# A change to a kernel

A Trainium2 kernel in Tile. Each change is traced through the code before it is run; then its result is given, and at the end why.

## The inputs

From the reference program:

~~~python
D_MODEL = 2048
BATCH = 1
SEQ = 256
DEPTH = 1
PLE_DIM = 256
N_HEADS = 16
HEAD_DIM = 128
D_ATTN = N_HEADS * HEAD_DIM
D_RNN = ((4 * D_MODEL // 3 + 255) // 256) * 256
N_RNN_BLOCKS = 16
RNN_BLOCK = D_RNN // N_RNN_BLOCKS
CONV_WIDTH = 4
LRU_C = 8.0
D_FF = ((8 * D_MODEL + 3 * 256 - 1) // (3 * 256)) * 256
Q_BLOCK = 128
EPS = 1e-6
IN_WIDTHS = (D_RNN, D_RNN, D_ATTN, D_ATTN, D_ATTN, D_MODEL, D_MODEL)
D_IN = sum(IN_WIDTHS)
IN_SPLIT_POINTS = tuple(int(v) for v in np.cumsum(IN_WIDTHS)[:-1])
DEPTH_2 = 2
D_MIX = D_MODEL
A_HEADS = 4
A_HEAD_DIM = 128
A_QK_HALF = A_HEAD_DIM // 2
D_A = A_HEADS * A_HEAD_DIM
B_HEADS = 8
B_HEAD_DIM = 128
D_B = B_HEADS * B_HEAD_DIM
DILATED_PATTERNS = ((128, 1), (512, 4), (2048, 16))
D_C = D_MIX - D_A - D_B
CONV_WIDTH_2 = 31
BLOCK = 128
N_BUCKETS = 32
MAX_DISTANCE = 2048
N_ATTN_HEADS = A_HEADS + B_HEADS
ALPHA = (2 * DEPTH_2) ** 0.25
BETA = (8 * DEPTH_2) ** -0.25
EPS_2 = 1e-5
D_IN_2 = sum(IN_SIZES)
def setup_inputs(seed=0):
    out = dict(first_inputs(seed))
    for name, value in second_inputs(seed + 1).items():
        if name != "x":
            out[name + "_2"] = value
    return out
def setup_inputs(seed=0):
    import zlib
    import numpy as np
    out = dict(_drawn_inputs(seed))
    spreads = {}
    factors = {'g_mix': 5.259,
     'b_rg_a': 8.0,
     'b_rg_x': 8.0,
     'q_gain': 8.0,
     'k_gain': 8.0,
     'g_ffn': 4.262,
     'g_ple': 27.907,
     'diff_lambda_2': 6.755,
     'diff_head_gain_2': 43.367,
     'conv_b_2': 8.0,
     'conv_ln_g_2': 41.856,
     'conv_ln_b_2': 38.124}
    for name, (base, spread) in spreads.items():
        noise = np.random.default_rng([zlib.crc32(name.encode()), seed]).standard_normal(out[name].shape)
        drawn = base * np.exp(spread * noise) if base else spread * noise
        out[name] = __import__('jax').numpy.asarray(drawn.astype(out[name].dtype))
    for name, factor in factors.items():
        out[name] = (out[name] * factor).astype(out[name].dtype)
    return out
~~~

## The kernel

This version passes the check below. Parts that the changes do not touch are left out, as marked.

~~~python
import math
from collections import deque
from contextlib import ExitStack
import numpy as np
import concourse.bass as bass
from concourse import mybir
from concourse._compat import with_exitstack
F32 = mybir.dt.float32
F32R = mybir.dt.float32r
AF = mybir.ActivationFunctionType
OP = mybir.AluOpType
AX = mybir.AxisListType
T = 256
D = 2048
KD = D // 128
D_RNN = 2816
KR = D_RNN // 128
RNN_BLOCK = 176
H1 = 16
D_FF = 5632
KF = D_FF // 128
EPS = 1e-6
EPS_2 = 1e-5
LRU_C = 8.0
DEPTH_2 = 2
A_H, B_H = 4, 8
TAPS = 31
ALPHA = (2 * DEPTH_2) ** 0.25
N_BUCKETS = 32
MAX_DISTANCE = 2048
NEG = -1e30
G = 8
LA = 3
N_CHUNKS = 7852
NT = -(-N_CHUNKS // G)
COL_XR, COL_GR, COL_Q, COL_K, COL_V, COL_GA, COL_GB = 0, 22, 44, 60, 76, 92, 108
C2_AQ, C2_AK, C2_AV, C2_AG = 0, 4, 8, 12
C2_BQ, C2_BK, C2_BV, C2_BG = 16, 24, 32, 40
C2_CU, C2_CGLU, C2_CG = 48, 52, 56
VW = 512
VEC = {}
def _vec_layout():
    at = 0
    for name, n in (
        ("g_mix", KD), ("conv_w", 4 * KR), ("conv_b", KR), ("b_rg_a", KR), ("b_rg_x", KR),
        ("lru_lambda", KR), ("q_gain", 1), ("k_gain", 1), ("g_ffn", KD), ("g_ple", KD),
        ("head_gain0", 1), ("head_gain1", 1), ("dw0", 4 * TAPS), ("dw1", 4 * TAPS),
        ("cb0", 4), ("cb1", 4), ("clg0", 4), ("clg1", 4), ("clb0", 4), ("clb1", 4),
        ("ln0", 2 * KD), ("ln1", 2 * KD), ("lam0", 256), ("lam1", 256),
    ):
        VEC[name] = (at, n)
        at += n
    return at
NV = _vec_layout()
def rg_span(m):
    lo = (m * 128) // RNN_BLOCK * RNN_BLOCK
    hi = min(((m * 128 + 127) // RNN_BLOCK + 1) * RNN_BLOCK, D_RNN)
    return range(lo // 128, (hi - 1) // 128 + 1)
@with_exitstack
def hybrid_kernel(ctx, tc, wst, xin, pin, vec, cst, relb, onehot, out, order):
    nc = tc.nc
    V, S, PE = nc.vector, nc.scalar, nc.tensor
    fix = ctx.enter_context(tc.tile_pool(name="fix", bufs=1))
    pool = ctx.enter_context(tc.tile_pool(name="pool", bufs=1))
    wp = ctx.enter_context(tc.tile_pool(name="wp", bufs=1))
    ps = ctx.enter_context(tc.tile_pool(name="ps", bufs=1, space=bass.MemoryType.PSUM))
    dram = ctx.enter_context(tc.tile_pool(name="dram", bufs=1, space=bass.MemoryType.DRAM))
    ctx.enter_context(tc.manual_schedule(engines={mybir.EngineType.PE}))
    SETS = {AF.Ln: "natural_log_exp_and_others", AF.Exp: "natural_log_exp_and_others",
            AF.Sigmoid: "sigmoid_and_others", AF.Tanh: "sigmoid_and_others",
            AF.Silu: "silu_and_others", AF.Sqrt: "sqrt_and_others",
            AF.Gelu_apprx_tanh: "gelu_apprx_tanh_and_others"}
    epoch = {"set": None, "ins": []}
    after = mybir.DependencyInfo(mybir.DependencyClass.NoSync, mybir.DependencyReason.DATA)
    def act(o, i, func, **kw):
        if func not in SETS:
            return S.activation(o, i, func, **kw)
        if SETS[func] != epoch["set"]:
            p = S.preload_act_table_set(SETS[func]).ins
            for q in epoch["ins"]:
                tc.add_manual_dep(p, q.name, after, reason="table order")
            epoch["set"], epoch["ins"] = SETS[func], [p]
        r = S.activation(o, i, func, **kw)
        tc.add_manual_dep(r.ins, epoch["ins"][0].name, after, reason="table order")
        epoch["ins"].append(r.ins)
        return r
    uid = [0]
    def nm(s):
        uid[0] += 1
        return f"{s}_{uid[0]}"
    def ct(dt=F32, cols=256):
        return pool.tile([128, cols], dt, name=nm("c"), tag="c", bufs=107)
    def wt(cols=384):
        return pool.tile([128, cols], F32, name=nm("w"), tag="w", bufs=11)
    def st(cols=2):
        return pool.tile([128, cols], F32, name=nm("s"), tag="s", bufs=24)
    def pm(cols=256):
        return ps.tile([128, cols], F32, name=nm("pm"), tag="mm", bufs=4)
    def pa(cols=512):
        return ps.tile([128, cols], F32, name=nm("pa"), tag="at", bufs=2)
    def pst(cols=512):
        return ps.tile([128, cols], F32, name=nm("pst"), tag="st", bufs=2)
    x = fix.tile([128, KD, T], F32, name="x")
    sv = fix.tile([128, NV], F32, name="sv")
    cs = fix.tile([128, 640], F32, name="cs")
    gm = fix.tile([128, KD], F32, name="gm")
# ... lines 107 to 110 left out
    onesD = fix.tile([128, 128], F32, name="onesD")
    ones5 = fix.tile([128, 128], F32, name="ones5")
    ones1 = fix.tile([128, 128], F32, name="ones1")
    negones = fix.tile([128, 128], F32, name="negones")
    e6 = fix.tile([128, 1], F32, name="e6")
    e5 = fix.tile([128, 1], F32, name="e5")
    one = fix.tile([128, 1], F32, name="one")
# ... lines 118 to 121 left out
    def vcol(name, j=0):
        at, n = VEC[name]
        assert j < n
        return sv[:, at + j:at + j + 1]
    hi_t, lo_t = {}, {}
    state = {"prep": LA + 1}
    def prep(t):
        raw = wp.tile([128, G * 128], F32, name=nm("raw"), tag="raw", bufs=LA + 2)
        nc.sync.dma_start(raw, wst[t])
        h = wp.tile([128, G * 128], F32R, name=nm("whi"), tag="whi", bufs=LA + 1)
        lo = wp.tile([128, G * 128], F32R, name=nm("wlo"), tag="wlo", bufs=LA + 1)
        n = 2 if t == 0 else 1
        for j in range(n):
            s = slice(j * G * 128 // n, (j + 1) * G * 128 // n)
            with tc.high_priority():
                act(h[:, s], raw[:, s], AF.Copy)
                V.tensor_tensor(lo[:, s], raw[:, s], h[:, s].bitcast(F32), op=OP.subtract)
        hi_t[t], lo_t[t] = h, lo
    def wnext(key, kr, mc, n=1):
        i = len(order)
        t, c = divmod(i, G)
        assert c + n <= G
        while state["prep"] <= min(t + LA, NT - 1):
            prep(state["prep"])
            state["prep"] += 1
        for j in range(n):
            order.append((key, kr, mc + j))
        for old in [o for o in hi_t if o < t]:
            del hi_t[old], lo_t[old]
        s = slice(c * 128, (c + n) * 128)
        return hi_t[t][:, s], lo_t[t][:, s]
    def mm3(o, w, a, first, last):
        wh, wl = w
        ah, al = a
        PE.matmul(o, wh, ah, start=first, stop=False)
        PE.matmul(o, wh, al, start=False, stop=False)
        PE.matmul(o, wl, ah, start=False, stop=last)
    sides = deque()
    def nothing():
        pass
    def side(n=1):
        for _ in range(n):
            if sides:
                sides.popleft()()
    def flush():
        while sides:
            sides.popleft()()
    def proj(key, mc, ops, krs=None, cols=256):
        o = pm(cols)
        krs = list(krs if krs is not None else range(len(ops)))
        for j, (kr, a) in enumerate(zip(krs, ops)):
            mm3(o, wnext(key, kr, mc), a, j == 0, j == len(ops) - 1)
        return o
    def proj4(keys, ops, cols=256, hooks={}):
        os = [pm(cols) for _ in keys]
        for kr, a in enumerate(ops):
            if kr in hooks:
                hooks[kr]()
            for o, (key, mc) in zip(os, keys):
                mm3(o, wnext(key, kr, mc), a, kr == 0, kr == len(ops) - 1)
        return os
    def vproj(key, mc, ops, scale_cols, sides_between=True):
        os = [pm(512) for _ in range(2)]
        for kr, (ah, al) in enumerate(ops):
            wh, wl = wnext(key, kr, mc, 4)
            first, last = kr == 0, kr == len(ops) - 1
            for b, o in enumerate(os):
                tb = slice(b * 128, (b + 1) * 128)
                PE.matmul(o, ah[:, tb], wh, start=first, stop=False)
                PE.matmul(o, ah[:, tb], wl, start=False, stop=False)
                PE.matmul(o, al[:, tb], wh, start=False, stop=last)
            if sides_between and kr % 4 == 3:
                side()
        v = []
        for b, o in enumerate(os):
            row = []
            for j in range(2):
                t = ct()
                src = o[:, j * 256:(j + 1) * 256]
                if scale_cols is None:
                    act(t, src, AF.Copy)
                else:
                    act(t, src, AF.Copy, scale=scale_cols[:, b:b + 1])
                row += [t[:, 0:128], t[:, 128:256]]
            v.append(row)
        return v
    def split(src):
        h, lo = ct(F32R), ct(F32R)
        act(h, src, AF.Copy)
        V.tensor_tensor(lo, src, h.bitcast(F32), op=OP.subtract)
        return h, lo
    def split_g(src, gcol):
        h, lo = ct(F32R), ct(F32R)
        act(h, src, AF.Copy, scale=gcol)
        V.scalar_tensor_tensor(lo, src, gcol, h.bitcast(F32), op0=OP.mult, op1=OP.subtract)
        return h, lo
    def rsqrt(ms, eps, mk):
        y0, s = mk(), mk()
        act(y0, ms, AF.Ln, bias=eps_t[eps])
        act(y0, y0, AF.Exp, scale=-0.5)
        epoch["ins"].append(act(s, y0, AF.Square).ins)
        V.scalar_tensor_tensor(s, ms, eps, s, op0=OP.add, op1=OP.mult)
        V.tensor_scalar(s, s, -0.5, 1.5, op0=OP.mult, op1=OP.add)
        V.tensor_tensor(y0, y0, s, op=OP.mult)
        return y0
    def add_sq(acc, src, first, E=V):
        if first:
            return act(acc, src, AF.Square)
        t = ct()
        r = act(t, src, AF.Square)
        E.tensor_tensor(acc, acc, t, op=OP.add)
        return r
    def rms_scale(acc):
        p = pst()
        PE.matmul(p[:, :256], onesD, acc, start=True, stop=True)
        return rsqrt(p[:, :256], EPS, ct)
    for t in range(KD // 2):
        if t <= LA:
            prep(t)
        nc.sync.dma_start(x[:, 2 * t:2 * t + 2], xin[:, 2 * t:2 * t + 2])
    ops, acc = [], ct()
    for k in range(KD):
        h, lo = ct(F32R), ct(F32R)
        V.tensor_scalar(h, x[:, k], gm[:, k:k + 1], None, op0=OP.mult)
        behind = V.scalar_tensor_tensor(lo, x[:, k], gm[:, k:k + 1], h.bitcast(F32), op0=OP.mult, op1=OP.subtract)
        ops.append((h, lo))
        with tc.high_priority():
            behind_s = add_sq(acc, x[:, k], k == 0, nc.gpsimd)
    rr = {}
    def late_loads():
        nc.sync.dma_start(sv, vec)
        nc.sync.dma_start(cs, cst[:, :640])
    def token_scale():
        rr["R"] = rms_scale(acc)
        pc = pst()
        for b in range(2):
            PE.matmul(pc[:, 2 * b:2 * b + 2], acc[:, b * 128:(b + 1) * 128], onesD[:, 0:2], start=True, stop=True)
        rr["Rc"] = rsqrt(pc[:, 0:4:2], EPS, st)
    first4 = proj4([("w_in", COL_XR), ("w_in", COL_GR), ("w_in", COL_XR + 1), ("w_in", COL_GR + 1)], ops,
                   hooks={3: late_loads, 13: token_scale})
    R, Rc = rr["R"], rr["Rc"]
    sp = pool.tile([128, KR], F32, name="sp")
    cneg = pool.tile([128, KR], F32, name="cneg")
    cpos = pool.tile([128, KR], F32, name="cpos")
# ... lines 266 to 270 left out
    qscale = pool.tile([128, 1], F32, name="qscale")
# ... lines 272 to 276 left out
    V.tensor_tensor(sp, sp, cpos, op=OP.add)
    V.tensor_scalar(cneg, sp, -LRU_C, None, op0=OP.mult)
    V.tensor_scalar(cpos, sp, LRU_C, None, op0=OP.mult)
    nlams, gcols = [], []
    for layer in range(DEPTH_2):
        lam_init = 0.8 - 0.6 * math.exp(-0.3 * layer)
        nlam, gcol = fix.tile([128, 1], F32, name=f"nlam{layer}"), fix.tile([128, 1], F32, name=f"gcol{layer}")
# ... lines 284 to 289 left out
        V.tensor_tensor(nlam, ls[:, 1:2], ls[:, 0:1], op=OP.subtract)
        V.tensor_scalar(nlam, nlam, -lam_init, None, op0=OP.add)
        V.tensor_scalar(gcol, vcol(f"head_gain{layer}"), 1.0 - lam_init, None, op0=OP.mult)
        nlams.append(nlam)
        gcols.append(gcol)
    stack.close()
    xc, xcs, gr, rt, it, yr = {}, {}, {}, {}, {}, {}
    def xr_job(m):
        o = first4[2 * m] if m < 2 else proj("w_in", COL_XR + m, ops)
        pad = wt(259)
        V.memset(pad[:, 0:3], 0.0)
        with tc.high_priority():
            V.tensor_tensor(pad[:, 3:259], o, R, op=OP.mult)
        c = ct()
        V.tensor_scalar(c, pad[:, 0:256], vcol("conv_w", m), vcol("conv_b", m), op0=OP.mult, op1=OP.add)
        for k in range(1, 4):
            V.scalar_tensor_tensor(c, pad[:, k:k + 256], vcol("conv_w", k * KR + m), c, op0=OP.mult, op1=OP.add)
        xc[m], xcs[m] = c, split(c)
    def gr_job(m):
        o = first4[2 * m + 1] if m < 2 else proj("w_in", COL_GR + m, ops)
        gr[m] = ct()
        with tc.high_priority():
            V.tensor_tensor(gr[m], o, R, op=OP.mult)
    def rg_job(m):
        span = rg_span(m)
        for key, d, b in (("rg_a", rt, "b_rg_a"), ("rg_x", it, "b_rg_x")):
            o = proj(key, m, [xcs[k] for k in span], span)
            d[m] = ct()
            with tc.high_priority():
                act(d[m], o, AF.Copy)
        for k in [k for k in xcs if all(k not in rg_span(mm) for mm in range(m + 1, KR))]:
            del xcs[k]
    at = {}
    def lru(ms):
        tt = {}
        def sig(ms):
            for m in ms:
                act(rt[m], rt[m], AF.Sigmoid, bias=vcol("b_rg_a", m))
                act(it[m], it[m], AF.Sigmoid, bias=vcol("b_rg_x", m))
        def tanh():
            for m in ms:
                tt[m] = ct()
                act(tt[m], rt[m], AF.Tanh, scale=cpos[:, m:m + 1])
                V.tensor_tensor(it[m], it[m], xc.pop(m), op=OP.mult)
        def decay():
            for m in ms:
                act(rt[m], rt[m], AF.Exp, scale=cneg[:, m:m + 1])
                s = ct()
                act(s, rt[m], AF.Square)
                V.scalar_tensor_tensor(tt[m], s, 1.0, tt[m], op0=OP.add, op1=OP.mult)
        def gelu():
            for m in ms:
                act(gr[m], gr[m], AF.Gelu_apprx_tanh)
        def root():
            for m in ms:
                act(tt[m], tt[m], AF.Sqrt)
                V.tensor_tensor(it[m], it[m], tt[m], op=OP.mult)
        def scan(ms):
            for m in ms:
                V.tensor_tensor_scan(tt[m], rt[m], it[m], initial=0.0, op0=OP.mult, op1=OP.add)
                V.tensor_tensor(gr[m], gr[m], tt[m], op=OP.mult)
                yr[m] = split(gr[m])
                del gr[m], rt[m], it[m], tt[m]
        h = (len(ms) + 1) // 2
        sides.extend([lambda: sig(ms[:h]), lambda: sig(ms[h:]), tanh, decay, gelu, root,
                      lambda: scan(ms[:h]), lambda: scan(ms[h:])])
    ready, batch = 0, []
    for m in range(KR):
# ... lines 358 to 361 left out
        while ready < KR and rg_span(ready)[-1] <= m - (m < KR - 1):
            rg_job(ready)
            side()
            batch.append(ready)
            ready += 1
            if len(batch) == 4 or ready == KR:
                lru(tuple(batch))
                batch = []
    assert ready == KR
    gates = {}
    def gate_job(m, col):
        o = proj("w_in", col + m, ops)
        t = ct()
        with tc.high_priority():
            V.tensor_tensor(t, o, R, op=OP.mult)
        gates[m] = t
    for m in range(KD):
        gate_job(m, COL_GA)
        side()
    flush()
    for m in range(KD):
        act(gates[m], gates[m], AF.Sigmoid)
    yrl = [yr.pop(m) for m in range(KR)]
    for m in range(KD):
        o = proj("w_rnn_out", m, yrl)
        V.tensor_tensor(gates[m], o, gates[m], op=OP.mult)
    mixr = dict(gates)
    gates.clear()
    del yrl
    def head_norm(src, gcol):
        s = ct()
        act(s, src, AF.Square)
        p = pst()
        PE.matmul(p[:, :256], ones1, s, start=True, stop=True)
        return p
    def head_job(col, gcol):
        o = proj("w_in", col, ops)
        q = ct()
        with tc.high_priority():
            V.tensor_tensor(q, o, R, op=OP.mult)
        s = ct()
        act(s, q, AF.Square)
        def fin():
            p = pst()
            PE.matmul(p[:, :256], ones1, s, start=True, stop=True)
            r = rsqrt(p[:, :256], EPS, ct)
            V.scalar_tensor_tensor(q, q, gcol, r, op0=OP.mult, op1=OP.mult)
        return q, fin
    yo = {}
    def stick_stages(h, q, k, v0, v1):
        d = {}
        def s1():
            p = pa()
            PE.matmul(p[:, 0:256], k[:, 0:128], q, start=True, stop=True)
            PE.matmul(p[:, 256:384], k[:, 128:256], q[:, 128:256], start=True, stop=True)
            z, t = wt(), wt()
            V.tensor_tensor(z, p[:, :384], maskneg, op=OP.add)
            act(t, z, AF.Abs)
            act(t, t, AF.Exp, scale=-1.0)
            act(t, t, AF.Ln, bias=one)
            V.scalar_tensor_tensor(t, z, 0.0, t, op0=OP.max, op1=OP.add)
            d["z"], d["t"] = z, t
        def s2():
            p = pa()
            t, z = d["t"], d["z"]
            PE.matmul(p[:, 0:256], negtri, t[:, 0:256], start=True, stop=False)
            PE.matmul(p[:, 128:256], negones, t[:, 256:384], start=False, stop=True)
            PE.matmul(p[:, 256:384], negtri, t[:, 256:384], start=True, stop=True)
            V.tensor_tensor(z, p[:, :384], z, op=OP.add)
            act(z, z, AF.Exp)
        def s3():
            p = pa()
            w = d["z"]
            PE.matmul(p[:, 0:256], v0, w[:, 0:256], start=True, stop=False)
            PE.matmul(p[:, 128:256], v1, w[:, 256:384], start=False, stop=True)
            yo[h] = split(p[:, 0:256])
            d.clear()
        return s1, s2, s3
    def interleave(stages):
        n = len(stages)
        k = len(stages[0])
        def step(i):
            for j in range(k - 1, -1, -1):
                if 0 <= i - 2 * j < n:
                    stages[i - 2 * j][j]()
        return [lambda i=i: step(i) for i in range(n + 2 * (k - 1))]
    for g in range(4):
        qs, ks = [], []
        late = []
        for lst, col, gc in ((qs, COL_Q, qscale), (ks, COL_K, vcol("k_gain"))):
            for j in range(4):
                q, fin = head_job(col + 4 * g + j, gc)
                lst.append(q)
                side()
                late.append(fin)
                if len(late) > 1:
                    late.pop(0)()
        v = vproj("w_in", COL_V + 4 * g, ops, Rc)
        late.pop(0)()
        flush()
        sides.extend(interleave([stick_stages(4 * g + j, qs[j], ks[j], v[0][j], v[1][j]) for j in range(4)]))
    del qs, ks, v, q, fin
    for m in range(KD):
        gate_job(m, COL_GB)
        side()
    flush()
    for m in range(KD):
        act(gates[m], gates[m], AF.Sigmoid)
    del ops
    yol = [yo.pop(h) for h in range(H1)]
    mix = []
    for m in range(KD):
        o = proj("w_attn_out", m, yol)
        V.tensor_tensor(gates[m], o, gates[m], op=OP.mult)
        V.tensor_tensor(gates[m], gates[m], mixr[m], op=OP.add)
        mix.append(split(gates[m]))
    gates.clear()
    mixr.clear()
    del yol
    ops = []
    acc = ct()
    for m in range(KD):
        o = proj("w_o", m, mix)
        V.tensor_tensor(x[:, m], o, x[:, m], op=OP.add)
        ops.append(split_g(x[:, m], vcol("g_ffn", m)))
        add_sq(acc, x[:, m], m == 0)
    del mix
    R = None
    bias = {}
    scratch = dram.tile([A_H + B_H, 128, 384], F32, name="scratch")
    rel_sb = pool.tile([N_BUCKETS, A_H + B_H], F32, name="rel_sb")
    nc.gpsimd.dma_start(rel_sb, relb)
    bt = {}
    def bias_load():
        oh = pool.tile([N_BUCKETS, 384], F32, name="oh", tag="w", bufs=11)
        nc.gpsimd.dma_start(oh, onehot)
        la, lb = wt(), wt()
        nc.gpsimd.dma_start(la, cst[:, 640:1024])
        nc.gpsimd.dma_start(lb, cst[:, 1024:1408])
        bt.update(oh=oh, la=la, lb=lb)
    def bias_rows(h):
        bt[h] = pool.tile([N_BUCKETS, 128], F32, name=nm("rb"), tag="c", bufs=107)
        V.tensor_copy(bt[h], rel_sb[:, h:h + 1].to_broadcast([N_BUCKETS, 128]))
    def bias_head(h):
        p = pa()
        PE.matmul(p[:, :384], bt.pop(h), bt["oh"], start=True, stop=True)
        r = wt()
        V.tensor_tensor(r, p[:, :384], bt["la" if h < A_H else "lb"], op=OP.add)
        nc.gpsimd.dma_start(scratch[h], r)
        bias[h] = ct()
        sc = scratch[h]
        nc.gpsimd.dma_start(bias[h], bass.AP(tensor=sc.tensor, offset=sc.offset + 127, ap=[[383, 128], [1, 256]]))
    sides.append(bias_load)
    sides.append(lambda: bias_rows(0))
    for h in range(A_H + B_H):
        sides.append(lambda h=h: (bias_rows(h + 1) if h + 1 < A_H + B_H else None, bias_head(h)))
    half = KF // 2
    for hf in range(2):
        hid = []
        for f in range(half):
            m = hf * half + f
            og = proj("w_ffn_gu", m, ops)
            ou = proj("w_ffn_gu", KF + m, ops) if R is None else None
            R = R if ou is None else rms_scale(acc)
            s = ct()
# ... lines 527 to 530 left out
            V.tensor_tensor(s, ou, s, op=OP.mult)
            hid.append(split(s))
        if hf:
            ops2, acc = [], ct()
            del ops
            psplit = []
            for k in range(2):
                t = ct()
                nc.gpsimd.dma_start(t, pin[:, k])
                psplit.append(split(t))
        for m in range(KD):
            o = proj("w_ffn_down", m, hid, range(hf * half, (hf + 1) * half))
            t = ct()
            V.tensor_tensor(t, o, R, op=OP.mult)
            V.tensor_tensor(x[:, m], x[:, m], t, op=OP.add)
            if hf:
                ops2.append(split_g(x[:, m], vcol("g_ple", m)))
                add_sq(acc, x[:, m], m == 0)
        del hid
    flush()
    bt.clear()
    ops = ops2
    del ops2
    pp = []
    for m in range(KD):
        o = proj("w_ple_proj", m, psplit)
        t = ct()
        act(t, o, AF.Copy)
        pp.append(t)
    R = rms_scale(acc)
    nops = []
    for m in range(KD):
        o = proj("w_ple_gate", m, ops)
        t = ct()
        V.tensor_tensor(t, o, R, op=OP.mult)
        act(t, t, AF.Sigmoid)
        V.tensor_tensor(t, t, pp[m], op=OP.mult)
        V.tensor_tensor(x[:, m], x[:, m], t, op=OP.add)
        nops.append(split(x[:, m]))
    ops = nops
    del nops, pp, psplit
    def softmax(p, h, scale):
        s = wt()
        b = bias[h]
        V.scalar_tensor_tensor(s[:, 0:256], p[:, 0:256], scale, b, op0=OP.mult, op1=OP.add)
        V.scalar_tensor_tensor(s[:, 256:384], p[:, 256:384], scale, b[:, 128:256], op0=OP.mult, op1=OP.add)
        mx, l = st(), st()
        V.reduce_max(mx[:, 0:1], s[:, 0:256], axis=AX.X)
        V.reduce_max(mx[:, 1:2], s[:, 256:384], axis=AX.X)
        V.tensor_scalar(mx, mx, -1.0, None, op0=OP.mult)
        act(s[:, 0:256], s[:, 0:256], AF.Exp, bias=mx[:, 0:1], accum_out=l[:, 0:1])
        act(s[:, 256:384], s[:, 256:384], AF.Exp, bias=mx[:, 1:2], accum_out=l[:, 1:2])
        V.reciprocal(l, l)
        return s, l
    def scale_rows(s, l):
        V.tensor_scalar(s[:, 0:256], s[:, 0:256], l[:, 0:1], None, op0=OP.mult)
        V.tensor_scalar(s[:, 256:384], s[:, 256:384], l[:, 1:2], None, op0=OP.mult)
    def scores(q, k, lo, hi):
        p = pa()
        PE.matmul(p[:, 0:256], q[lo:hi, 128:256], k[lo:hi, :], start=True, stop=True)
        PE.matmul(p[:, 256:384], q[lo:hi, 0:128], k[lo:hi, 0:128], start=True, stop=True)
        return p
    def transposed(s):
        p = pa()
        PE.transpose(p[:, 0:128], s[:, 256:384], ident)
        PE.transpose(p[:, 128:256], s[:, 0:128], ident)
        PE.transpose(p[:, 256:384], s[:, 128:256], ident)
        w = wt()
        act(w, p[:, :384], AF.Copy)
        return w
    def weighted(w, v0, v1):
        p = pa()
        PE.matmul(p[:, 0:256], v0, w[:, 0:256], start=True, stop=False)
        PE.matmul(p[:, 128:256], v1, w[:, 256:384], start=False, stop=True)
        return p[:, 0:256]
    def dil_stages(h, q, k, v0, v1, res):
        d = {}
        def s1():
            d["s"], l = softmax(scores(q, k, 0, 128), A_H + h, 128.0 ** -0.5)
            scale_rows(d["s"], l)
        def s2():
            d["w"] = transposed(d.pop("s"))
        def s3():
            o = weighted(d.pop("w"), v0, v1)
            t = ct()
            V.tensor_copy(t, o)
            res[h] = t
        return s1, s2, s3
    def diff_stages(h, q, k, v0, v1, nlam, gcol, res):
        d = {}
        def s1():
            d["a"], l = softmax(scores(q, k, 0, 64), h, 64.0 ** -0.5)
            scale_rows(d["a"], l)
        def s1b():
            s, l = softmax(scores(q, k, 64, 128), h, 64.0 ** -0.5)
            a = d["a"]
            V.tensor_tensor(l, l, nlam.to_broadcast([128, 2]), op=OP.mult)
            V.scalar_tensor_tensor(a[:, 0:256], s[:, 0:256], l[:, 0:1], a[:, 0:256], op0=OP.mult, op1=OP.add)
            V.scalar_tensor_tensor(a[:, 256:384], s[:, 256:384], l[:, 1:2], a[:, 256:384], op0=OP.mult, op1=OP.add)
        def s2():
            d["w"] = transposed(d.pop("a"))
        def s3():
            o = weighted(d.pop("w"), v0, v1)
            t, s = ct(), ct()
            act(t, o, AF.Copy)
            act(s, o, AF.Square)
            d["t"], d["s"] = t, s
        def s4():
            t = d.pop("t")
            p = pst()
            PE.matmul(p[:, :256], ones1, d.pop("s"), start=True, stop=True)
            r = rsqrt(p[:, :256], EPS_2, ct)
            V.scalar_tensor_tensor(t, t, gcol, r, op0=OP.mult, op1=OP.mult)
            res[h] = t
        return s1, s1b, s2, s3, s4
    for layer in range(DEPTH_2):
        W = f"w_in_2_{layer}"
# ... lines 648 to 650 left out
        dq = deque()
        def folded(o):
            wgb = st()
            t = ct()
            with tc.high_priority():
                V.tensor_copy(wgb, o[:, 256:258])
                V.tensor_scalar(wgb[:, 0:1], wgb[:, 0:1], -1.0, None, op0=OP.mult)
                V.scalar_tensor_tensor(t, ln["mean"], wgb[:, 0:1], o[:, 0:256], op0=OP.mult, op1=OP.add)
            V.tensor_tensor(t, t, ln["r"], op=OP.mult)
            return t, wgb[:, 1:2]
        def glu(c, u, g):
            s = ct()
            act(s, g[0], AF.Sigmoid, **({} if g[1] is None else {"bias": g[1]}))
            pad = wt(286)
            V.memset(pad[:, 0:30], 0.0)
            if u[1] is None:
                V.tensor_tensor(pad[:, 30:286], u[0], s, op=OP.mult)
            else:
                V.scalar_tensor_tensor(pad[:, 30:286], u[0], u[1], s, op0=OP.add, op1=OP.mult)
            hp.append(pad)
            a = ct()
            cacc.append(a)
            def tap(k):
                wcol = vcol(f"dw{layer}", 4 * k + c)
                if k == 0:
                    V.tensor_scalar(a, pad[:, 0:256], wcol, vcol(f"cb{layer}", c), op0=OP.mult, op1=OP.add)
                else:
                    V.scalar_tensor_tensor(a, pad[:, k:k + 256], wcol, a, op0=OP.mult, op1=OP.add)
            for k in range(TAPS):
                dq.append(lambda k=k: tap(k))
        def bg(n):
            for _ in range(n):
                if dq:
                    dq.popleft()()
        if layer:
            o4 = proj4([(W, C2_CU), (W, C2_CGLU), (W, C2_CU + 1), (W, C2_CGLU + 1)], dgs, 258, {2: stats})
            o4 = [folded(o) for o in o4]
            ops = []
            for c in range(4):
                if c > 1:
                    o4 += [folded(proj(W, col + c, dgs, cols=258)) for col in (C2_CU, C2_CGLU)]
                glu(c, o4[2 * c], o4[2 * c + 1])
                for m in range(4 * c, 4 * c + 4):
                    normed(m, nc.gpsimd if m % 2 else V)
                    ops.append(split(x[:, m]))
            del dgs, o4
        else:
            for c in range(4):
                glu(c, (proj(W, C2_CU + c, ops), None), (proj(W, C2_CGLU + c, ops), None))
        def plain(col):
            o = proj(W, col, ops)
            t = ct()
            with tc.high_priority():
                act(t, o, AF.Copy)
            return t
        aq, ak = [], []
        for lst, col in ((aq, C2_AQ), (ak, C2_AK)):
            for j in range(A_H):
                lst.append(plain(col + j))
                bg(4)
        av = vproj(W, C2_AV, ops, None)
        bg(16)
        res_a, res_b = {}, {}
        sides.extend(interleave([diff_stages(h, aq[h], ak[h], av[0][h], av[1][h], nlam, gcol, res_a) for h in range(A_H)]))
        del aq, ak, av
        cn = {}
        def conv_sum():
            s = ct()
            V.tensor_tensor(s, cacc[0], cacc[1], op=OP.add)
            V.tensor_tensor(s, s, cacc[2], op=OP.add)
            V.tensor_tensor(s, s, cacc[3], op=OP.add)
            cn["s"] = s
        def conv_center():
            p = pst()
            PE.matmul(p[:, :256], ones5, cn.pop("s"), start=True, stop=True)
            for c in range(4):
                V.tensor_tensor(cacc[c], cacc[c], p[:, :256], op=OP.subtract)
            q = ct()
            for c in range(4):
                add_sq(q, cacc[c], c == 0)
            cn["q"] = q
        def conv_norm():
            p = pst()
            PE.matmul(p[:, :256], ones5, cn.pop("q"), start=True, stop=True)
            r = rsqrt(p[:, :256], EPS_2, ct)
            for c in range(4):
                V.tensor_tensor(cacc[c], cacc[c], r, op=OP.mult)
        for g in range(2):
            bq, bk = [], []
            for lst, col in ((bq, C2_BQ), (bk, C2_BK)):
                for j in range(4):
                    lst.append(plain(col + 4 * g + j))
                    bg(5 if g == 0 else 4)
                    side()
            bv = vproj(W, C2_BV + 4 * g, ops, None)
            bg(16)
            assert not sides
            seq = interleave([dil_stages(4 * g + j, bq[j], bk[j], bv[0][j], bv[1][j], res_b) for j in range(4)])
            if g == 1:
                assert not dq
                hp.clear()
                conv_sum()
                seq.insert(3, conv_center)
                seq.insert(6, conv_norm)
            sides.extend(seq)
            del bq, bk, bv
        pre = {}
        for c in range(4):
            for name, col in (("cg", C2_CG), ("ag", C2_AG), ("bg", C2_BG)):
                pre[name, c] = plain(col + c)
                side()
        assert not sides
        flush()
        yops, sc = [], []
        def gated(key, kr, value):
            t = pre.pop(key)
            act(t, t, AF.Silu)
            V.tensor_tensor(t, value, t, op=OP.mult)
            yops.append((kr, split(t)))
        for h in range(4, B_H):
            o = proj(W, C2_BG + h, ops)
            if h == 4:
                for c in range(4):
                    act(cacc[c], cacc[c], AF.Silu, bias=vcol(f"clb{layer}", c), scale=vcol(f"clg{layer}", c))
                    sc.append(split(cacc[c]))
                late = []
            t = ct()
            act(t, o, AF.Silu)
            V.tensor_tensor(t, res_b.pop(h), t, op=OP.mult)
            late.append((4 + h, split(t)))
            gated(("ag", h - 4), h - 4, res_a.pop(h - 4))
            gated(("bg", h - 4), h, res_b.pop(h - 4))
        for c in range(4):
            gated(("cg", c), 12 + c, proj(f"conv_pw_2_{layer}", c, sc))
        yops += late
        del sc, late, t
        cacc.clear()
        del ops
        last = layer == DEPTH_2 - 1
        lnat = VEC[f"ln{layer}"][0]
        accd, accq = ct(), ct()
        shift = ct()
        krs = [kr for kr, _ in yops]
        yo2 = [a for _, a in yops]
        dgs = []
        def centred(m):
            if m == 0:
                V.tensor_copy(accd, x[:, 0])
                act(accq, x[:, 0], AF.Square)
            elif m < KD - 1:
                V.tensor_tensor(accd, accd, x[:, m], op=OP.add)
                add_sq(accq, x[:, m], False)
            if not last:
                h, lo = ct(F32R, 258), ct(F32R, 258)
                gb = sv[:, lnat + 2 * m:lnat + 2 * m + 2]
                act(h[:, 0:256], x[:, m], AF.Copy, scale=gb[:, 0:1])
                V.tensor_copy(h[:, 256:258], gb)
                V.scalar_tensor_tensor(lo[:, 0:256], x[:, m], gb[:, 0:1], h[:, 0:256].bitcast(F32),
                                       op0=OP.mult, op1=OP.subtract)
                V.tensor_tensor(lo[:, 256:258], gb, h[:, 256:258].bitcast(F32), op=OP.subtract)
                dgs.append((h, lo))
        for m in range(KD):
            o = proj(f"w_out_2_{layer}", m, yo2, krs)
            if m == 0:
                V.scalar_tensor_tensor(x[:, 0], x[:, 0], ALPHA, o, op0=OP.mult, op1=OP.add)
                continue
            if m == 1:
                p = pst()
                PE.matmul(p[:, :256], ones1, x[:, 0], start=True, stop=True)
                act(shift, p[:, :256], AF.Copy)
                V.tensor_tensor(x[:, 0], x[:, 0], shift, op=OP.subtract)
                centred(0)
# ... lines 823 to 829 left out
        ln = {}
        def stats():
            pd, pq = pst(), pst()
            PE.matmul(pd[:, 0:256], onesD, accd, start=True, stop=False)
            PE.matmul(pq[:, 0:256], onesD, accq, start=True, stop=False)
            PE.matmul(pd[:, 0:256], onesD, x[:, KD - 1], start=False, stop=True)
            PE.matmul(pq[:, 0:256], onesD, sq, start=False, stop=True)
            var, mean = ct(), ct()
            act(var, pd[:, 0:256], AF.Square)
            act(mean, pd[:, 0:256], AF.Copy)
            V.tensor_tensor(var, pq[:, 0:256], var, op=OP.subtract)
            ln["mean"], ln["r"] = mean, rsqrt(var, EPS_2, ct)
        def normed(m, E=V, E2=V):
            E.tensor_tensor(x[:, m], x[:, m], ln["mean"], op=OP.subtract)
            E2.tensor_tensor(x[:, m], x[:, m], ln["r"], op=OP.mult)
            act(x[:, m], x[:, m], AF.Identity, bias=sv[:, lnat + 2 * m + 1:lnat + 2 * m + 2],
                scale=sv[:, lnat + 2 * m:lnat + 2 * m + 1])
        if last:
            stats()
            for m in range(KD):
                E = nc.gpsimd if m % 4 == 3 else V
# ... lines 851 to 853 left out
def _bucket(d):
    d = np.maximum(d, 0)
    exact = N_BUCKETS // 2
    df = np.maximum(d, 1).astype(np.float64)
    large = exact + (np.log(df / exact) / math.log(MAX_DISTANCE / exact) * (N_BUCKETS - exact)).astype(np.int64)
    return np.where(d < exact, d, np.minimum(large, N_BUCKETS - 1))
# ... lines 860 to 875 left out
    def put(name, z):
        at, n = VEC[name]
        v[:, at:at + n] = np.asarray(z).reshape(n, 128).T
# ... lines 879 to 887 left out
        at, n = VEC[f"lam{i}"]
# ... lines 889 to 897 left out
    for key, name in (("rg_a", "w_rg_a"), ("rg_x", "w_rg_x")):
# ... lines 899 to 904 left out
    for i, (key, kr, mc) in enumerate(order):
        w[i // G, :, i % G] = mats[key][kr * 128:(kr + 1) * 128, mc * 128:(mc + 1) * 128]
    return w.reshape(NT, 128, G * 128)
def kernel(**inputs):
# ... lines 909 to 913 left out
    def ein(name, shape):
        return nc.dram_tensor(name, shape, F32, kind="ExternalInput").ap()
# ... lines 916 to 918 left out
    out = nc.dram_tensor("out_dram", (128, KD, T), F32, kind="ExternalOutput").ap()
# ... lines 920 to 937 left out
~~~

## The check

Each version is built for the chip and then run in the instruction-level simulator with its race detector on. The run must end, and the outputs must be finite and agree with the reference within bounds. A version can fail by a data race, a semaphore race, a deadlock, NaN or inf, wrong values, a read of memory that it has not written, or a refusal by the build. The simulator fills memory that was never written with NaN and refuses most reads of bytes that still belong to an earlier tile. Tile gives a tile its slot at its first write; tiles of one tag take their slots in the order in which the code first writes them, while other ready work may be reordered; a deadlock over slots is found when the kernel is built. The race detector takes semaphore waits and drains, with what follows from them, as order. Queue order serves between TensorE's matmuls and transposes, except in the row-tile case below; on another engine it does not order a compute instruction's write after an earlier compute instruction's read, whatever the distance. It also counts as data races, when nothing orders them, two engines on one PSUM bank and 32-partition quadrant, reads included; two matmuls from different row tiles of one tiling mode into one bank and quadrant; and two Pool instructions in which different Q7 cores both read or both write the same 16 partitions, the cores being counted from each operand's start partition. A wait on an engine's compute instruction covers its earlier compute instructions. Most reads of SBUF or PSUM bytes last written under another tensor's name are refused, padding included.

## Change 1, to the kernel above

~~~diff
--- before.py
+++ after.py
@@ -33,6 +33,7 @@
 LA = 3
 N_CHUNKS = 7852
 NT = -(-N_CHUNKS // G)
+NC, NP = 31, 40
 COL_XR, COL_GR, COL_Q, COL_K, COL_V, COL_GA, COL_GB = 0, 22, 44, 60, 76, 92, 108
 C2_AQ, C2_AK, C2_AV, C2_AG = 0, 4, 8, 12
 C2_BQ, C2_BK, C2_BV, C2_BG = 16, 24, 32, 40
@@ -88,8 +89,25 @@
     def nm(s):
         uid[0] += 1
         return f"{s}_{uid[0]}"
-    def ct(dt=F32, cols=256):
-        return pool.tile([128, cols], dt, name=nm("c"), tag="c", bufs=107)
+    def ct(cols=256):
+        return pool.tile([128, cols], F32, name=nm("c"), tag="c", bufs=NC)
+    def pair():
+        return pool.tile([128, 516], F32R, name=nm("p"), tag="p", bufs=NP)
+    def pair_ct():
+        t = pool.tile([128, 516], F32, name=nm("p"), tag="p", bufs=NP)
+        return t[:, 0:256], t[:, 256:512]
+    class Paired:
+        def __init__(self, n):
+            self.n, self.half = n, None
+        def __call__(self):
+            if self.half is not None:
+                t, self.half = self.half, None
+            elif self.n > 0:
+                t, self.half = pair_ct()
+                self.n -= 1
+            else:
+                t = ct()
+            return t
     def wt(cols=384):
         return pool.tile([128, cols], F32, name=nm("w"), tag="w", bufs=11)
     def st(cols=2):
@@ -152,10 +170,20 @@
         return hi_t[t][:, s], lo_t[t][:, s]
     def mm3(o, w, a, first, last):
         wh, wl = w
-        ah, al = a
-        PE.matmul(o, wh, ah, start=first, stop=False)
-        PE.matmul(o, wh, al, start=False, stop=False)
-        PE.matmul(o, wl, ah, start=False, stop=last)
+        PE.matmul(o[:, 0:512], wh, a[:, 0:512], start=first, stop=False)
+        PE.matmul(o[:, 0:256], wl, a[:, 0:256], start=False, stop=last)
+    def mm3_gb(o, w, a, first, last):
+        wh, wl = w
+        PE.matmul(o, wh, a[:, 0:258], start=first, stop=False)
+        PE.matmul(o, wh, a[:, 258:516], start=False, stop=False)
+        PE.matmul(o, wl, a[:, 0:258], start=False, stop=last)
+    def total(o, t=None):
+        if t is None:
+            t = ct()
+        with tc.high_priority():
+            act(t, o[:, 256:512], AF.Copy)
+            V.tensor_tensor(t, t, o[:, 0:256], op=OP.add)
+        return t
     sides = deque()
     def nothing():
         pass
@@ -166,30 +194,30 @@
     def flush():
         while sides:
             sides.popleft()()
-    def proj(key, mc, ops, krs=None, cols=256):
-        o = pm(cols)
+    def proj(key, mc, ops, krs=None, gb=False, t=None):
+        o = pm(258 if gb else 512)
         krs = list(krs if krs is not None else range(len(ops)))
         for j, (kr, a) in enumerate(zip(krs, ops)):
-            mm3(o, wnext(key, kr, mc), a, j == 0, j == len(ops) - 1)
-        return o
-    def proj4(keys, ops, cols=256, hooks={}):
-        os = [pm(cols) for _ in keys]
+            (mm3_gb if gb else mm3)(o, wnext(key, kr, mc), a, j == 0, j == len(ops) - 1)
+        return o if gb else total(o, t)
+    def proj4(keys, ops, gb=False, hooks={}):
+        os = [pm(258 if gb else 512) for _ in keys]
         for kr, a in enumerate(ops):
             if kr in hooks:
                 hooks[kr]()
             for o, (key, mc) in zip(os, keys):
-                mm3(o, wnext(key, kr, mc), a, kr == 0, kr == len(ops) - 1)
-        return os
+                (mm3_gb if gb else mm3)(o, wnext(key, kr, mc), a, kr == 0, kr == len(ops) - 1)
+        return os if gb else [total(o) for o in os]
     def vproj(key, mc, ops, scale_cols, sides_between=True):
         os = [pm(512) for _ in range(2)]
-        for kr, (ah, al) in enumerate(ops):
+        for kr, a in enumerate(ops):
             wh, wl = wnext(key, kr, mc, 4)
             first, last = kr == 0, kr == len(ops) - 1
             for b, o in enumerate(os):
                 tb = slice(b * 128, (b + 1) * 128)
-                PE.matmul(o, ah[:, tb], wh, start=first, stop=False)
-                PE.matmul(o, ah[:, tb], wl, start=False, stop=False)
-                PE.matmul(o, al[:, tb], wh, start=False, stop=last)
+                PE.matmul(o, a[:, tb], wh, start=first, stop=False)
+                PE.matmul(o, a[:, tb], wl, start=False, stop=False)
+                PE.matmul(o, a[:, 256 + b * 128:384 + b * 128], wh, start=False, stop=last)
             if sides_between and kr % 4 == 3:
                 side()
         v = []
@@ -206,15 +234,17 @@
             v.append(row)
         return v
     def split(src):
-        h, lo = ct(F32R), ct(F32R)
+        a = pair()
+        h, lo = a[:, 0:256], a[:, 256:512]
         act(h, src, AF.Copy)
         V.tensor_tensor(lo, src, h.bitcast(F32), op=OP.subtract)
-        return h, lo
+        return a
     def split_g(src, gcol):
-        h, lo = ct(F32R), ct(F32R)
+        a = pair()
+        h, lo = a[:, 0:256], a[:, 256:512]
         act(h, src, AF.Copy, scale=gcol)
         V.scalar_tensor_tensor(lo, src, gcol, h.bitcast(F32), op0=OP.mult, op1=OP.subtract)
-        return h, lo
+        return a
     def rsqrt(ms, eps, mk):
         y0, s = mk(), mk()
         act(y0, ms, AF.Ln, bias=eps_t[eps])
@@ -241,10 +271,11 @@
         nc.sync.dma_start(x[:, 2 * t:2 * t + 2], xin[:, 2 * t:2 * t + 2])
     ops, acc = [], ct()
     for k in range(KD):
-        h, lo = ct(F32R), ct(F32R)
+        a = pair()
+        h, lo = a[:, 0:256], a[:, 256:512]
         V.tensor_scalar(h, x[:, k], gm[:, k:k + 1], None, op0=OP.mult)
         behind = V.scalar_tensor_tensor(lo, x[:, k], gm[:, k:k + 1], h.bitcast(F32), op0=OP.mult, op1=OP.subtract)
-        ops.append((h, lo))
+        ops.append(a)
         with tc.high_priority():
             behind_s = add_sq(acc, x[:, k], k == 0, nc.gpsimd)
     rr = {}
@@ -305,18 +336,15 @@
         for k in range(1, 4):
             V.scalar_tensor_tensor(c, pad[:, k:k + 256], vcol("conv_w", k * KR + m), c, op0=OP.mult, op1=OP.add)
         xc[m], xcs[m] = c, split(c)
+    gr_tile = Paired(6)
     def gr_job(m):
-        o = first4[2 * m + 1] if m < 2 else proj("w_in", COL_GR + m, ops)
-        gr[m] = ct()
-        with tc.high_priority():
-            V.tensor_tensor(gr[m], o, R, op=OP.mult)
+        o = first4[2 * m + 1] if m < 2 else proj("w_in", COL_GR + m, ops, t=gr_tile())
+        gr[m] = o
+        V.tensor_tensor(gr[m], o, R, op=OP.mult)
     def rg_job(m):
         span = rg_span(m)
         for key, d, b in (("rg_a", rt, "b_rg_a"), ("rg_x", it, "b_rg_x")):
-            o = proj(key, m, [xcs[k] for k in span], span)
-            d[m] = ct()
-            with tc.high_priority():
-                act(d[m], o, AF.Copy)
+            d[m] = proj(key, m, [xcs[k] for k in span], span)
         for k in [k for k in xcs if all(k not in rg_span(mm) for mm in range(m + 1, KR))]:
             del xcs[k]
     at = {}
@@ -371,21 +399,21 @@
     gates = {}
     def gate_job(m, col):
         o = proj("w_in", col + m, ops)
-        t = ct()
         with tc.high_priority():
-            V.tensor_tensor(t, o, R, op=OP.mult)
-        gates[m] = t
+            V.tensor_tensor(o, o, R, op=OP.mult)
+        gates[m] = o
     for m in range(KD):
         gate_job(m, COL_GA)
         side()
     flush()
     for m in range(KD):
         act(gates[m], gates[m], AF.Sigmoid)
+    mix_tile, mixr = Paired(5), {}
     yrl = [yr.pop(m) for m in range(KR)]
     for m in range(KD):
-        o = proj("w_rnn_out", m, yrl)
-        V.tensor_tensor(gates[m], o, gates[m], op=OP.mult)
-    mixr = dict(gates)
+        o = proj("w_rnn_out", m, yrl, t=mix_tile())
+        V.tensor_tensor(o, o, gates[m], op=OP.mult)
+        mixr[m] = o
     gates.clear()
     del yrl
     def head_norm(src, gcol):
@@ -395,10 +423,8 @@
         PE.matmul(p[:, :256], ones1, s, start=True, stop=True)
         return p
     def head_job(col, gcol):
-        o = proj("w_in", col, ops)
-        q = ct()
-        with tc.high_priority():
-            V.tensor_tensor(q, o, R, op=OP.mult)
+        q = proj("w_in", col, ops)
+        V.tensor_tensor(q, q, R, op=OP.mult)
         s = ct()
         act(s, q, AF.Square)
         def fin():
@@ -500,7 +526,7 @@
         nc.gpsimd.dma_start(lb, cst[:, 1024:1408])
         bt.update(oh=oh, la=la, lb=lb)
     def bias_rows(h):
-        bt[h] = pool.tile([N_BUCKETS, 128], F32, name=nm("rb"), tag="c", bufs=107)
+        bt[h] = pool.tile([N_BUCKETS, 128], F32, name=nm("rb"), tag="c", bufs=NC)
         V.tensor_copy(bt[h], rel_sb[:, h:h + 1].to_broadcast([N_BUCKETS, 128]))
     def bias_head(h):
         p = pa()
@@ -551,12 +577,9 @@
     bt.clear()
     ops = ops2
     del ops2
-    pp = []
+    pp, pp_tile = [], Paired(4)
     for m in range(KD):
-        o = proj("w_ple_proj", m, psplit)
-        t = ct()
-        act(t, o, AF.Copy)
-        pp.append(t)
+        pp.append(proj("w_ple_proj", m, psplit, t=pp_tile()))
     R = rms_scale(acc)
     nops = []
     for m in range(KD):
@@ -683,12 +706,12 @@
                 if dq:
                     dq.popleft()()
         if layer:
-            o4 = proj4([(W, C2_CU), (W, C2_CGLU), (W, C2_CU + 1), (W, C2_CGLU + 1)], dgs, 258, {2: stats})
+            o4 = proj4([(W, C2_CU), (W, C2_CGLU), (W, C2_CU + 1), (W, C2_CGLU + 1)], dgs, True, {2: stats})
             o4 = [folded(o) for o in o4]
             ops = []
             for c in range(4):
                 if c > 1:
-                    o4 += [folded(proj(W, col + c, dgs, cols=258)) for col in (C2_CU, C2_CGLU)]
+                    o4 += [folded(proj(W, col + c, dgs, gb=True)) for col in (C2_CU, C2_CGLU)]
                 glu(c, o4[2 * c], o4[2 * c + 1])
                 for m in range(4 * c, 4 * c + 4):
                     normed(m, nc.gpsimd if m % 2 else V)
@@ -697,12 +720,8 @@
         else:
             for c in range(4):
                 glu(c, (proj(W, C2_CU + c, ops), None), (proj(W, C2_CGLU + c, ops), None))
-        def plain(col):
-            o = proj(W, col, ops)
-            t = ct()
-            with tc.high_priority():
-                act(t, o, AF.Copy)
-            return t
+        def plain(col, t=None):
+            return proj(W, col, ops, t=t)
         aq, ak = [], []
         for lst, col in ((aq, C2_AQ), (ak, C2_AK)):
             for j in range(A_H):
@@ -754,10 +773,10 @@
                 seq.insert(6, conv_norm)
             sides.extend(seq)
             del bq, bk, bv
-        pre = {}
+        pre, pre_tile = {}, Paired(6)
         for c in range(4):
             for name, col in (("cg", C2_CG), ("ag", C2_AG), ("bg", C2_BG)):
-                pre[name, c] = plain(col + c)
+                pre[name, c] = plain(col + c, pre_tile())
                 side()
         assert not sides
         flush()
@@ -801,14 +820,15 @@
                 V.tensor_tensor(accd, accd, x[:, m], op=OP.add)
                 add_sq(accq, x[:, m], False)
             if not last:
-                h, lo = ct(F32R, 258), ct(F32R, 258)
+                a = pair()
+                h, lo = a[:, 0:258], a[:, 258:516]
                 gb = sv[:, lnat + 2 * m:lnat + 2 * m + 2]
                 act(h[:, 0:256], x[:, m], AF.Copy, scale=gb[:, 0:1])
                 V.tensor_copy(h[:, 256:258], gb)
                 V.scalar_tensor_tensor(lo[:, 0:256], x[:, m], gb[:, 0:1], h[:, 0:256].bitcast(F32),
                                        op0=OP.mult, op1=OP.subtract)
                 V.tensor_tensor(lo[:, 256:258], gb, h[:, 256:258].bitcast(F32), op=OP.subtract)
-                dgs.append((h, lo))
+                dgs.append(a)
         for m in range(KD):
             o = proj(f"w_out_2_{layer}", m, yo2, krs)
             if m == 0:
~~~

### Trace

1. The hunks in diff order.
 - Constants: `NC, NP = 31, 40`.
 - Tag "c" drops from 107 slots to 31. A new tag "p" has 40 slots of 516 columns, F32R (`pair`) or F32 (`pair_ct`). `Paired(n)` hands out 2n half tiles from n slots, then falls back to `ct`.
 - `mm3`: one 512-column matmul plus one of 256 columns. `mm3_gb` keeps three of 258. `total` folds columns 256:512 onto 0:256 of one PSUM bank.
 - `proj`, `proj4`, `vproj`: "mm" tiles of 512 or 258 columns, results now in SBUF.
 - `split`, `split_g`, the first operand loop and `centred`: one "p" tile replaces two "c" tiles.
 - `gr_job` uses `Paired(6)`; `rg_job`, `gate_job` and `head_job` work in the tile that `total` returns.
 - `w_rnn_out`: `Paired(5)` for `mixr`. `w_ple_proj`: `Paired(4)`. `pre`: `Paired(6)`. `bias_rows`: bufs=NC. `plain` passes `t`.

2. `mm3` arithmetic. The first matmul writes wh·[ah|al] to columns 0:512, 2048 bytes, exactly one bank, with `start=first`. The second adds wl·ah on 0:256. With `start` on the first matmul alone, all 512 columns start clear and are then overwritten, and later ones accumulate. `total` adds the halves: wh·ah + wl·ah + wh·al, the same three terms as before. Columns 256:512 never see `stop=True`; the Trainium skill's PSUM page says that `last_mm` behaves as 0x0, so values do not depend on it. Closed on values.

3. `total`: does ScalarE meet VectorE in one bank? `act(t, o[:, 256:512], AF.Copy)` writes `t`, and `V.tensor_tensor(t, t, o[:, 0:256])` reads `t`, so the dependence orders them. VectorE has only one PSUM input. The 258-column path returns `o` unfolded to `folded`, which reads 0:256 and 256:258, both written by `mm3_gb`. Closed.

4. `vproj`: `a[:, 256 + b * 128:384 + b * 128]` is 256:384 for b=0 and 384:512 for b=1, the lo half. In `centred`, h is 0:258 and lo is 258:516, matching `mm3_gb`. The four last columns of a normal pair are never written, and `mm3` stops at 512. Closed.

5. Space, in bytes per partition, with 32-byte padding. Old "c": 107 × 1056 = 112992. New: 31 × 1024 + 40 × 2080 = 31744 + 83200 = 114944. The other printed tiles: x 16384, sv 4320 (NV = 1076), cs 2560, gm 64, four ones tiles 2048, e6/e5/one 96; raw 20480; whi and wlo 32768; "w" 16896; "s" 768; sp/cneg/cpos 288, qscale 32, rel_sb 64, nlam and gcol 128. These sum to 96896. Total 211840 against about 208 KiB, so about 1,000 remain. What `stack.close()` closes is in omitted lines, so the total is left open; the printed part fits.

6. Slots of "c" in the recurrent phase. After the m=21 trip the tiles are R, xc 16..21 (6), gr 16..21 (6, since `Paired(6)` covered m=2..13), and rt/it 16..21 (12): 25. The gate jobs add one each. If the omitted loop lines drain two sides per trip, the fifth gate makes 30 before `scan` frees eight. This is close to 31 but not over; the exact point depends on omitted lines 358 to 361, so no finding here.

7. Slots of "p" in the same phase. `ops` holds 16 slots until the `COL_GB` gates. Each `yr[m] = split(gr[m])` takes one. At m=21, under the same assumption: 16 + yr 0..15 (16) + xcs 17..21 (5) = 37. After the last `rg_job` the xcs are gone, and after `flush()` the count is 16 + 22 = 38. Below 40. Closed.

8. The `w_rnn_out` loop:
 `mix_tile, mixr = Paired(5), {}`
 `yrl = [yr.pop(m) for m in range(KR)]`
 `o = proj("w_rnn_out", m, yrl, t=mix_tile())`
 Is there room in "p" for five more tiles? Every `proj` here reads all 22 `yrl` tiles, so none is released before the PE matmuls of m=15. The 16 `ops` tiles are still needed by `head_job`, `vproj` and the second `gate_job`. So 38 slots are held and 2 are free.
 - m=0: `half` is None and n=5, so `pair_ct()` gives pair 1, first written in `total`: slot 39. m=1 takes its second half.
 - m=2: pair 2, slot 40. m=3 takes its half.
 - m=4: n=3, so pair 3 is created; its first write is `act(t, o[:, 256:512], AF.Copy)`. It needs a 41st slot.
 Can an earlier pair go free? `mixr[0]` to `mixr[3]` live in pairs 1 and 2 and are read in the `w_attn_out` loop by `V.tensor_tensor(gates[m], gates[m], mixr[m], op=OP.add)`. The gr pairs are already released, their last reads being in `scan`, so they are not in the 38. Nothing frees before m=15.

9. Could PE reach m=15 and release `yrl` while that write waits? `pm` has bufs=4. The PSUM tile of m=4 is held because its `total` has not run. The totals for m=5 onward cannot help: m=5 writes the other half of pair 3, m=6 to m=9 need pairs 4 and 5, and tiles of one tag are first written in code order. The PSUM tiles of m=4, 5, 6, 7 fill all four slots. The matmul of m=8 waits for the m=4 tile, which waits for a "p" slot, which waits for the m=15 matmuls behind m=8 in the fixed PE order (`manual_schedule` on PE). The cycle is closed. `high_priority` in `total` reorders ready work only and makes no slot.

10. The remaining places, briefly. With `hid` (22) and FFN `ops` (16) the "p" count is 38, within 40. In the second half, `psplit` adds 2 for 40, and `ops2` starts after `ops` is last read. `mix` (16) follows `yol` (16) with the `mixr` pairs, 37 at most. None of these is met before step 8.

11. Ranking. The slot cycle at `w_rnn_out` m=4 holds on every schedule, being a count of 41 against `NP = 40` with no release in between, and it is found when the kernel is built. The unfinished space total of step 5 is only a possibility. The PSUM folding and column maps close. The forecast is a deadlock over "p" slots, reported at build.

Verdict before the run: it deadlocks (chance of passing: 4 in 100).

### Result

The version deadlocked.

~~~text
DeadlockException: Deadlock detected!
Tile p_839_4662 (needed by I-4726, InstActivation from kernel.py::78) is waiting for a slot of tag 'p' of pool 'pool' (bufs=40); all of that tag's slots are held by p_14_125, p_15_129, p_17_135, p_19_141, p_21_147, p_23_153, p_259_1397, p_25_159, p_260_1402, p_269_1456, p_270_1461, p_27_165, p_29_171, p_31_177, p_33_183, p_35_189, p_366_1968, p_367_1973, p_379_2037, p_37_195, p_380_2042, p_39_201, p_41_207, p_43_213, p_483_2621, p_484_2626, p_492_2661, p_493_2666, p_599_3237, p_600_3242, p_608_3277, p_609_3282, p_702_3790, p_703_3795, p_712_3849, p_713_3854, p_774_4230, p_783_4284, p_800_4402, [cut]
Tile whi_881_4934 (needed by I-4936, InstActivation from kernel.py::78) is waiting for a slot of tag 'whi' of pool 'wp' (bufs=4); all of that tag's slots are held by whi_866_4837, whi_870_4863, whi_873_4885, whi_876_4907.
Tile pm_879_4923 (needed by I-4924, InstMatmult from kernel.py::173) is waiting for a slot of tag 'mm' of pool 'ps' (bufs=4); all of that tag's slots are held by pm_840_4663, pm_850_4729, pm_858_4790, pm_868_4856.
Tile raw_898_5051 (needed by I-5052, InstDMACopy from kernel.py::148) is waiting for a slot of tag 'raw' of pool 'wp' (bufs=5); all of that tag's slots are held by raw_880_4932, raw_883_4954, raw_886_4976, raw_890_5002, raw_893_5024.
If the tiles on a line above must be live at the same time, raise bufs= for their tag or give some of them another tag.
  line 941, in kernel: with _tile.TileContext(nc) as tc:
~~~

## Trying a fix

Steps 8 and 9 found this: `p_839_4662` is pair 3, the 41st claim on bufs=40. The cut holder list shows `ops`, the `yr` splits and `p_800_4402`; the `mm` line shows four PSUM tiles held. `Paired(5)` must shrink to the two free slots.

~~~diff
--- before.py
+++ after.py
@@ -409,5 +409,5 @@
     for m in range(KD):
         act(gates[m], gates[m], AF.Sigmoid)
-    mix_tile, mixr = Paired(5), {}
+    mix_tile, mixr = Paired(2), {}
     yrl = [yr.pop(m) for m in range(KR)]
     for m in range(KD):
~~~

Tag "p" then peaks at 38 + 2 = 40 here. Twelve `mixr` tiles move to "c". With R they make 13; the second gates add 16 for 29, and the attention heads with their temporaries also stay at 29, below 31. No space is added. The risk lies later: bias, `cacc`, results and projections in the second model briefly claim more than 31 "c" slots, and rely on matmuls ahead to release some. Chance of passing: 74 in 100.

The patched version passed the check.

The run confirms that two pairs fit and that the build orders the version; it was not run on a chip. It does not confirm the counts in "c". The patch cures the fault and gives up three of the five pairs. The forecast's "Twelve `mixr` tiles move to "c"" is wrong: twelve lie there, but six were there already. The heads' "stay at 29" is also wrong: they peak at 27. No further place needed mending.

## Why change 1 failed

The deciding rule comes from the message and the code: a tile gets a slot only when one of its tag's `bufs` is free. Before the change the `w_rnn_out` loop claimed no new SBUF tile for its product, which was written over `gates[m]`. Operands, gates and R together held 44 + 32 + 16 + 1 = 93 of the 107 "c" slots.

On a chip. The build stops while the instructions are being ordered, so no program exists and nothing reaches a chip.

The trace in hindsight. Steps 8 and 9 decided it, with the right cause.

Step 1 is too wide in "results now in SBUF": with `gb=True`, `proj` and `proj4` still return their PSUM tiles, as step 3 says, and `vproj` copied its results to SBUF before the change too.

Step 10 is false in "`psplit` adds 2 for 40": `ops` had its last read before `psplit` is written, so the count there is 22 + 2 = 24. It peaks at 39, when 15 `ops2` pairs have been added: the last `ops2` pair is written from the m=15 `w_ffn_down` result, after the last read of `hid`.

Step 6 and the m=21 count of step 7 assumed how left-out lines drain `sides`. Step 5 left the space total open. The patched version keeps every tag's size and passed, so the space suffices, and the "c" tag, for which step 6 counted 30 of 31, caused no deadlock.

To carry over. When results are moved into a pool tag that already holds operands, count the tag's live tiles at each loop whose operands stay live to its last trip. Then check whether the undrained PSUM tiles stop the fixed PE order before that trip.
